# A change to a kernel

A Trainium2 kernel in raw Bass. Each change is traced through the code before it is run; then its result is given, and at the end why.

## The inputs

From the reference program:

~~~python
D_MODEL = 1024
BATCH = 1
SEQ = 512
DEPTH = 1
GRID_W = 64
CTX_LEN = 256
D_FF = 2816
MACARON_WEIGHT = 0.5
S5_WIDTH = 512
S5_GROUP = 16
S5_GROUPS = S5_WIDTH // S5_GROUP
S5_STATE = 64
GLA_HEADS = 4
GLA_DK = 64
GLA_DV = 128
GLA_KEY = GLA_HEADS * GLA_DK
GLA_VAL = GLA_HEADS * GLA_DV
GLA_GATE_RANK = 16
GLA_GATE_NORM = 16.0
GLA_CHUNK = 64
N_DIR = 2
N_BRANCH = 2
N_MOD = 9
RMS_EPS = 1e-6
D_IN = S5_WIDTH + 2 * GLA_KEY + 2 * GLA_VAL + N_DIR * GLA_GATE_RANK + N_BRANCH * D_MODEL
kernel_name = 'hybrid_s5_gla_macaron_dit_layer'
f32 = jnp.float32
~~~

The reference program's inputs, by name, type and shape:

~~~text
x: float32 [1, 512, 1024]
c: float32 [1, 1024]
ctx: float32 [1, 256, 1024]
c_ctx: float32 [1024]
ada_w: float32 [1, 1024, 9216]
ada_b: float32 [1, 9216]
ffn1_norm: float32 [1, 1024]
ffn1_w_gate: float32 [1, 1024, 2816]
ffn1_w_up: float32 [1, 1024, 2816]
ffn1_w_down: float32 [1, 2816, 1024]
mix_norm: float32 [1, 1024]
w_in: float32 [1, 1024, 4128]
s5_lambda_re: float32 [1, 2, 32, 64]
s5_lambda_im: float32 [1, 2, 32, 64]
s5_log_dt: float32 [1, 2, 32]
s5_b_re: float32 [1, 2, 32, 64, 16]
s5_b_im: float32 [1, 2, 32, 64, 16]
s5_c_re: float32 [1, 2, 32, 16, 64]
s5_c_im: float32 [1, 2, 32, 16, 64]
s5_d: float32 [1, 512]
s5_glu_w: float32 [1, 512, 512]
s5_glu_b: float32 [1, 512]
s5_out: float32 [1, 512, 1024]
gla_gate_up: float32 [1, 2, 16, 256]
gla_gate_b: float32 [1, 2, 256]
gla_norm: float32 [1, 512]
gla_out: float32 [1, 512, 1024]
w_o: float32 [1, 1024, 1024]
ffn2_norm: float32 [1, 1024]
ffn2_w_gate: float32 [1, 1024, 2816]
ffn2_w_up: float32 [1, 1024, 2816]
ffn2_w_down: float32 [1, 2816, 1024]
final_norm: float32 [1024]
~~~

## The kernel

This version passes the check below. Parts that the changes do not touch are left out, as marked.

~~~python
from contextlib import ExitStack
import math
import numpy as np
import concourse.bass as bass
from concourse import mybir
F32 = mybir.dt.float32
F32R = mybir.dt.float32r
I32 = mybir.dt.int32
ALU = mybir.AluOpType
ACT = mybir.ActivationFunctionType
AX = mybir.AxisListType
P = 128
D = 1024
KD = D // P
FF = 2816
NL, NC = 512, 256
NT = NL + NC
# ... lines 18 to 22 left out
CH = 8
NCH = NT // CH
# ... lines 25 to 28 left out
RANK = 16
# ... lines 30 to 40 left out
class Seg:
    def __init__(self, jobs, tiles, side, late=False):
        self.jobs, self.step = jobs, 2 if side else 1
        self.down0 = 2 * tiles * self.step
        self.count = self.down0 + (2 * KD if late else KD)
    def gu(self, v):
        return self.jobs + v * self.step
    def side(self, v):
# ... lines 49 to 55 left out
        self.reps, self.tiles, self.side, self.segs, self.units, self.jobs = reps, tiles, side, segs, units, jobs
        self.late = late
# ... lines 58 to 61 left out
def _parts(spec):
    parts, segs, units, jobs = [], 0, 0, 0
    for reps, tiles, side, late in spec:
        p = Part(reps, tiles, side, late, segs, units, jobs)
        parts.append(p)
        segs, units, jobs = segs + reps, units + reps * p.useg, jobs + reps * p.jseg
# ... lines 68 to 107 left out
UNIT, JOB = {}, {}
# ... lines 109 to 129 left out
NADA = 9 * KD
# ... lines 131 to 183 left out
    for name, count, jobs in (("k", 2, JOB["k"]), ("q0", 1, JOB["q0"]), ("glr", 1, JOB["glr"]), ("q1", 1, JOB["q1"]), ("v", 4, JOB["v"]),
                              ("ga", 8, JOB["ga"]), ("wo", 4, JOB["wo"])):
# ... lines 186 to 213 left out
def build(nc, a, out):
# ... lines 215 to 218 left out
    u_scr = nc.dram_tensor("u_scr", [CH, GC, G, NCH], F32).ap()
# ... lines 220 to 237 left out
    h_hi = place("h_hi", [P, KD, NT], F32R)
    h_lo = place("h_lo", [P, KD, NT], F32R)
# ... lines 240 to 244 left out
    mod = place("mod", [P, NADA, 2], F32)
    amul = place("amul", [P, 3, KD, 2], F32)
# ... lines 247 to 264 left out
    gu = place("gu", [P, 2, NT], F32)
# ... lines 266 to 291 left out
    glr = mix("glr", [4 * RANK, NT])
# ... lines 293 to 395 left out
    ps = nc.alloc_psum_tensor("ps", [P, 8, 512], F32)
    def lat(j):
        return ps[:, 2 * (j % 4), :]
    def ctx_(j):
        return ps[:, 2 * (j % 4) + 1, :]
# ... lines 401 to 413 left out
    def two(t, b):
        return t[:, 2 * b:2 * b + 2, :]
    def lam_p(c):
        return ps[:, 2 * c + 1, :].rearrange("p (k g) -> p k g", g=DG)
    def scan_part(c, shape):
# ... lines 419 to 424 stand in the diff
        return lat(j)[:, c0:c0 + 2 * KD].rearrange("p (t v) -> p t v", v=2)
    def ada_vec(g, v):
        return ada_acc[:, v + ada_acc0(g), :]
    def ada_sum_cols(j):
        return lat(j)[:, ADA_COL:ADA_COL + 2 * KD]
    def ada_late(j):
        return ctx_(j)[:, 0:2 * KD].rearrange("p (t v) -> p t v", v=2)
# ... lines 432 to 442 stand in the diff
        return ctx_(JOB["glr"] + 1)[:, 0:NC]
    def rows_lat():
        return ctx_(JOB["q1"])[:, NC:NC + 4]
    def rows_ctx():
        return ctx_(JOB["q1"])[:, NC + 4:NC + 6]
    def rstd_lat():
        return ctx_(JOB["q0"])
    def rstd_ctx():
        return ctx_(JOB["q1"])[:, 0:NC]
    with ExitStack() as es:
        def sem(name):
            return es.enter_context(nc.semaphore(name))
# ... lines 455 to 476 left out
        root_ok = sem("root_ok")
        root_inv = sem("root_inv")
        shift_ok = sem("shift_ok")
        silu_c = sem("silu_c")
        cols_ok = sem("cols_ok")
# ... lines 482 to 487 stand in the diff
        rows_half_ok = [sem("rows_half0"), sem("rows_half1")]
        root_half_ok = [sem("root_half0"), sem("root_half1")]
        rstd_half_ok = [sem("rstd_half0"), sem("rstd_half1")]
        spread_half_ok = [sem("spread_half0"), sem("spread_half1")]
        sqb_ok = sem("sqb_ok")
        ssqb_ok = sem("ssqb_ok")
        xnb_ok = sem("xnb_ok")
        hb_hi_ok = sem("hb_hi_ok")
# ... lines 496 to 507 left out
        h_hi_ok = sem("h_hi_ok")
# ... lines 509 to 603 left out
        def _(sp):
            def unit(n, src, view):
                s = n % 4 if isinstance(n, int) else None
                sp.wait_ge(w_split, n + 1)
                sp.dma_start(view, src).then_inc(w_here[s], 16)
# ... lines 609 to 626 left out
            def s5_batch(i):
                sp.wait_ge(s5_in_used, i + 1)
                gs = bass.ds(i * 8, 8)
                for d in range(NDIR):
                    for q, name in enumerate(("s5_b_re", "s5_b_im")):
                        src = a[name][0, d, gs].rearrange("g p c -> p g c")
                        sp.dma_start(bm[64 * q:64 * q + 64, d, :, :], src).then_inc(s5_in, 16)
                        sp.dma_start(bms[64 - 64 * q:128 - 64 * q, d, :, :], src).then_inc(s5_in, 16)
# ... lines 635 to 637 left out
            def ffn(first, pre, parts, with_ada):
# ... lines 639 to 641 left out
                def seg(part, i):
                    tiles = part.tiles
                    u0 = first + part.units
# ... lines 645 to 704 left out
            for q in range(4):
                for p in (2 * q, 2 * q + 1):
                    was_read(sp, GJ["u", p])
                for g in range(8):
                    dst = u_scr[:, :, 8 * q + g, :].rearrange("t c n -> c t n")
                    sp.dma_start(dst, u_t[GC * g:GC * g + GC, q, :, :]).then_inc(u_out, 16)
# ... lines 711 to 783 left out
            for t in range(4):
                for ready, c in ((out_low, slice(0, 512)), (out_high, slice(512, D))):
                    sp.wait_ge(ready, t + 1)
# ... lines 787 to 789 left out
        def _(pool):
# ... lines 791 to 798 left out
            def parts(s, cols, made):
                pool.tensor_scalar(w_hi[:, s, 0:cols], w_raw[:, s, 0:cols], 1.0, 1.0, ALU.mult, ALU.mult)\
                    .then_inc(hi_made, 1)
                pool.wait_ge(hi_made, made)
                pool.tensor_tensor(w_lo[:, s, 0:cols], w_raw[:, s, 0:cols], w_hi[:, s, 0:cols].bitcast(F32),
                                   ALU.subtract).then_inc(w_split, 1)
# ... lines 805 to 808 left out
            def split_low_rank(n):
# ... lines 810 to 812 left out
                src = w_raw[:, s, 0:c].rearrange("p (k c) -> p k c", k=KD)
                hi = w_hi[:, s, 0:c].rearrange("p (k c) -> p k c", k=KD)
                side = w_lo[:, s, 0:2 * c].rearrange("p (k h c) -> p h k c", k=KD, h=2)
                pool.tensor_scalar(hi, src, 1.0, 1.0, ALU.mult, ALU.mult).then_inc(hi_made, 1)
                pool.tensor_scalar(side[:, 1, :, :], src, 1.0, 1.0, ALU.mult, ALU.mult)
                pool.wait_ge(hi_made, n + 1)
                pool.tensor_tensor(side[:, 0, :, :], src, hi.bitcast(F32), ALU.subtract).then_inc(w_split, 1)
            def ffn(units, jobs, parts_, fresh):
                def seg(part, i):
                    js = Seg(jobs + part.jobs, part.tiles, part.side)
# ... lines 823 to 858 left out
            for b, (kind, n, i) in enumerate(BLOCKS):
# ... lines 860 to 862 left out
                if kind == "down":
                    src, hi, lo = raw_down(n, i), down_half(w_hi, b), down_half(w_lo, b)
                else:
                    src, hi, lo = block_source(n, i), half_of(w_hi, b), half_of(w_lo, b)
                pool.tensor_tensor(lo, src, hi.bitcast(F32), ALU.subtract).then_inc(block_lo, 1)
        @block.tensor
        def _(pe):
            def split_mm(terms):
                last = None
                first = True
                for n, term in enumerate(terms):
# ... lines 874 to 876 left out
                    sh, sl, moving = term
# ... lines 878 to 883 left out
            def wv(s, k, c):
                return [w[:, s, 0:k * c].rearrange("p (k c) -> p k c", k=k) for w in (w_hi, w_lo)]
# ... lines 886 to 988 left out
            def sum_rows(o, tiles, added):
                pe.wait_ge(*added)
                for c, t in enumerate(tiles):
                    last = pe.matmul(o[:, c:c + 1], ssq[:, P * t:P * t + P], ones[:, 0:1], start=True, stop=True)
                last.then_inc(rows_done, 1)
            def spread(o, tiles, made):
                pe.wait_ge(*made)
                for c, t in enumerate(tiles):
# ... lines 997 to 1003 left out
                last.then_inc(rows_half_ok[h], 1)
            def half_spread(h):
                pe.wait_ge(rstd_half_ok[h], 1)
                for t in range(2):
                    last = pe.matmul(rstd_half(h)[:, P * t:P * t + P], root[:, 2 * h + t:2 * h + t + 1].to_broadcast([P, P]), ident[:, :],
# ... lines 1009 to 1030 stand in the diff
                        half_spread(1)
# ... lines 1032 to 1038 stand in the diff
                    tiles = part.tiles
                    u0 = units + part.units
                    un = i * part.useg + u0
                    js = Seg(jobs + part.jobs, tiles, part.side, part.late)
                    def slot_free(j):
                        pe.wait_ge(slot_read[j % 4], j // 4 + i * (part.jseg // 4))
                    joint = 2 if two and part.segs + i == 0 else 0
                    for v in range(joint):
# ... lines 1047 to 1060 stand in the diff
                        if not two and part.segs + i == 0 and v < 3:
                            if v == 0:
                                first_jobs(un, js.jobs)
                            continue
                        s, j = (u0 + v) % 4, js.gu(v)
# ... lines 1066 to 1069 left out
                        wh, wl = wv(s, KD, P)
                        terms = []
                        for k in range(KD):
                            if v == 0 and part.segs == 0:
                                terms.append((h_ok, KD * norms + k + 1))
                            if two:
                                mv = [(h_hi[:, k, 384 * q:384 * q + 384], h_lo[:, k, 384 * q:384 * q + 384],
                                       (lat, ctx_)[q](j)[:, 0:384]) for q in range(2)]
                            else:
                                mv = [(h_hi[:, k, 0:NL], h_lo[:, k, 0:NL], lat(j))]
                            terms.append((wh[:, k, :], wl[:, k, :], mv))
# ... lines 1081 to 1094 left out
                    def down_step(e, k):
# ... lines 1096 to 1101 left out
                        wh, wl = wv((u0 + 2 * tiles + v) % 4, tiles, 256)
# ... lines 1103 to 1111 left out
                    def lat_step(e, k):
# ... lines 1113 to 1118 left out
                        wh, wl = wv((u0 + 2 * tiles + v) % 4, tiles, P * part.per_down)
# ... lines 1120 to 1125 left out
                    def ctx_step(e):
                        j = js.down_ctx(e)
                        slot_free(j)
                        wh, wl = wv((u0 + 2 * tiles + e // part.per_down) % 4, tiles, P * part.per_down)
# ... lines 1130 to 1156 left out
            def tall_terms(name, q, j, toks, c=P):
                n = UNIT[name] + q
                wh, wl = wv(n % 4, KD, c)
# ... lines 1160 to 1170 left out
            def input_part(p):
                q, j = p // 2, GJ["u", p]
                n, c = UNIT["u"] + q, slice(NL, NT) if p % 2 else slice(0, NL)
# ... lines 1174 to 1176 left out
                wh, wl = wv(n % 4, KD, P)
                split_mm([(wh[:, k, :], wl[:, k, :], [(h_hi[:, k, c], h_lo[:, k, c], lat(j)[:, 0:c.stop - c.start])])
                          for k in range(KD)]).then_inc(job_done, 1)
            def latents(name, q, j, c, k0, k1):
                wh, wl = wv((UNIT[name] + q) % 4, KD, c)
                for k in range(k0, k1):
                    for r, (st, h) in enumerate(((wl, h_hi), (wh, h_lo), (wh, h_hi))):
                        last = pe.matmul(lat(j)[0:c, :], st[:, k, :], h[:, k, 0:NL], start=(k == 0 and r == 0),
                                         stop=(k == KD - 1 and r == 2))
                return last
            def contexts(name, q, j, c):
                wh, wl = wv((UNIT[name] + q) % 4, KD, c)
                for k in range(KD):
                    pe.wait_ge(hc_ok, k + 1)
                    for r, (st, h) in enumerate(((wl, h_hi), (wh, h_lo), (wh, h_hi))):
                        last = pe.matmul(ctx_(j)[0:c, 0:NC], st[:, k, :], h[:, k, NL:NT], start=(k == 0 and r == 0),
# ... lines 1193 to 1213 stand in the diff
            latents("k", 0, JOB["k"], P, 0, KD)
            spread(rstd_ctx(), range(4, 6), (rstdc_ok, 1))
            pe.wait_ge(w_split, UNIT["k"] + 6)
            wait_read(pe, JOB["k"] + 1)
            latents("k", 1, JOB["k"] + 1, P, 0, KD)
            for k in range(KD):
                pe.wait_ge(hc_ok, k + 1)
                last = low_rank(k, ctx_(JOB["glr"])[0:4 * RANK, 0:NC], slice(NL, NT))
# ... lines 1222 to 1224 left out
            def gate_logits(p):
# ... lines 1226 to 1228 left out
                for q in range(2):
                    last = pe.matmul((lat, ctx_)[q](j)[:, 0:384], gate_up[:, d, P * ti:P * ti + P],
                                     glr[:, 384 * q:384 * q + 384], start=True, stop=True)
                last.then_inc(job_done, 1)
            pe.wait_ge(small_in, 16 * (SMALL + 4))
            was_read(pe, JOB["glr"])
# ... lines 1235 to 1368 left out
            def out_product(name, i, j, yh, yl, ready=None):
# ... lines 1370 to 1372 left out
                wh, wl = wv(n % 4, 4, 256)
# ... lines 1374 to 1394 left out
            def out_job(q, j, c):
# ... lines 1396 to 1398 left out
                wh, wl = wv(n % 4, KD, P)
# ... lines 1400 to 1421 left out
            def block_product(q, i, bank, opens, closes):
# ... lines 1423 to 1427 left out
                wh, wl = (half_of(w, b).rearrange("p (k c) -> p k c", c=P) for w in (w_hi, w_lo))
# ... lines 1429 to 1467 left out
            def down(m):
                banks, f = DOWN_BANKS[m], 2 * (m % 2)
                pe.wait_ge(gated_lo, 4 * m + 4)
                for e in range(KD):
# ... lines 1472 to 1482 left out
                    wh, wl = down_half(w_hi, b), down_half(w_lo, b)
# ... lines 1484 to 1505 left out
        def _(act):
# ... lines 1507 to 1514 left out
            for name, n in rows:
                src = a[name]
                while len(src.shape) > 1:
                    src = src.rearrange("a b -> (a b)") if len(src.shape) == 2 else src.rearrange("a b c -> (a b c)")
                act.dma_start(vecs[r0:r0 + n, :], src.rearrange("(r p) -> r p", p=P)).then_inc(vec_in, 16)
# ... lines 1520 to 1536 left out
            act.activation(vt[:, :], lat(j)[:, 0:P], ACT.Copy).then_inc(slot_read[j % 4], 1)
# ... lines 1538 to 1544 left out
            act.activation(root[:, :], root[:, :], ACT.Sqrt, bias=eps[:, :], scale=1.0 / D).then_inc(root_ok, 1)
# ... lines 1546 to 1553 left out
            act.activation(ada_row[:, 0, 0:512], lat(j)[0:2, :], ACT.Copy).then_inc(row_ok, 1)
            def s5_trig():
# ... lines 1556 to 1559 left out
                act.activation(s5t[:, 11, :], s5t[:, 10, :], ACT.Sin, bias=halfpi[:, :], scale=-1.0).then_inc(s5_act, 1)
# ... lines 1561 to 1575 left out
            def norm(q, j, n):
# ... lines 1577 to 1591 left out
                for k in range(KD):
                    act.wait_ge(xn_ok, KD * q + k + 1)
                    act.activation(h_hi[:, k, 0:n], gu[:, k % 2, 0:n], ACT.Identity, bias=mod[:, 24 * q + k, 0:1])\
                        .then_inc(h_hi_ok, 1)
# ... lines 1596 to 1599 left out
            def fold_copies(g):
# ... lines 1601 to 1606 left out
                act.activation(fold_sb[64:P, 0:w], other[0:64, 0:w], ACT.Copy).then_inc(fold_copied, 1)
# ... lines 1608 to 1614 left out
            def ffn(jobs, parts, n, act_base, blocks_of_h=None, tile_hi=None):
                def seg(part, i):
                    js = Seg(jobs + part.jobs, part.tiles, part.side)
                    g = ADA_START + part.segs + i
                    for f in range(part.tiles):
                        jg, ju = js.gu(2 * f), js.gu(2 * f + 1)
                        dst, src = silu[:, f % 2, 0:n], lat(jg)
                        if n == NT:
                            dst, src = dst.rearrange("p (b c) -> p b c", b=2), both(jg, 384)
                        act.wait_ge(job_done, (jg + 1) + i * part.jseg)
                        act.activation(dst, src, ACT.Silu).then_inc(slot_read[jg % 4], 1)
# ... lines 1626 to 1628 left out
                        if part.side:
                            j = js.side(2 * f)
                            act.wait_ge(job_done, (j + 1) + i * part.jseg)
                            s5_side(i, f, j)
                            s5_out(i, f, (slot_read[j % 4], (j // 4 + 1) + i * (part.jseg // 4)))
                        dst, src = act_hi[:, f, 0:n], lat(ju)
                        if n == NT:
# ... lines 1636 to 1641 stand in the diff
                            blocks_of_h(f)
                        if n == NT and part.segs == 0 and f == 0:
                            s5_trig()
                        if part.side and f % 2:
                            act.wait_ge(k_ok, i * 2 + (f // 2 + 1))
# ... lines 1647 to 1657 left out
            for k in range(KD):
                for c, v in ((slice(0, NL), 0), (slice(NL, NT), 1)):
                    ins = act.activation(h_hi[:, k, c], scaled[:, k, c], ACT.Identity, bias=mod[:, k, v:v + 1])
                ins.then_inc(h_hi_ok, 1)
# ... lines 1662 to 1671 left out
            act.activation(root[:, 0:4], rows_lat(), ACT.Sqrt, bias=eps[:, :], scale=1.0 / D).then_inc(root_lat, 1)
# ... lines 1673 to 1680 left out
            for k in range(KD):
                act.wait_ge(xn_ok, KD + k + 1)
                act.activation(h_hi[:, k, 0:NL], gu[:, k % 2, 0:NL], ACT.Identity, bias=mod[:, 24 + k, 0:1])\
                    .then_inc(h_hi_ok, 1)
# ... lines 1685 to 1687 left out
            act.activation(root[:, 4:6], rows_ctx(), ACT.Sqrt, bias=eps[:, :], scale=1.0 / D).then_inc(root_ctx, 1)
# ... lines 1689 to 1706 left out
            for d in range(2):
                for r in (RANK * d, RANK * (2 + d)):
                    act.dma_start(gate_up[r:r + RANK, d, :], a["gla_gate_up"][0, d]).then_inc(small_in, 16)
# ... lines 1710 to 1712 left out
            def softplus(p):
# ... lines 1714 to 1717 left out
                link(act.activation(g[:, :].rearrange("p (b c) -> p b c", b=2), both(GJ["z", p], 384), ACT.Abs,
                                    bias=vt[:, 124 + 2 * (p % 2) + p // 2:125 + 2 * (p % 2) + p // 2]))
                link(act.activation(g[:, :], g[:, :], ACT.Exp, scale=-1.0))
                act.activation(g[:, :], g[:, :], ACT.Ln, bias=ones[:, 0:1]).then_inc(z_a, 1)
# ... lines 1722 to 1729 left out
            def take_v(t):
                j = JOB["vt"] + t
                is_done(act, j)
                act.activation(v_sb[:, t, :], lat(j), ACT.Copy).then_inc(slot_read[j % 4], 1)
# ... lines 1734 to 1739 left out
            def take_u(p):
# ... lines 1741 to 1744 left out
                act.activation(u_t[:, q, :, c], by_place[:, ::-1, :], ACT.Copy).then_inc(slot_read[j % 4], 1)
# ... lines 1746 to 1786 left out
            act.activation(r_sb[:, 0, :], lat(GJ["r", 0]), ACT.Copy).then_inc(slot_read[GJ["r", 0] % 4], 1)
# ... lines 1788 to 1806 left out
            for name, b, j in CHUNK_JOBS:
# ... lines 1808 to 1812 left out
                elif name == "r":
                    if b == 3:
                        act.wait_ge(o_rs, 1)
                        act.activation(oms[:, :], oms[:, :], ACT.Sqrt, bias=eps[:, :], scale=1.0 / DV).then_inc(o_rs, 1)
                    act.activation(r_sb[:, b, :], lat(j), ACT.Silu).then_inc(slot_read[j % 4], 1)
                else:
                    src = lat(j)[:, 0:4 * NCH].rearrange("p (g c) -> p c g", g=4)
# ... lines 1820 to 1824 left out
                    act.activation(xs[:, 0:nctx, dgs], ctxs, ACT.Copy).then_inc(slot_read[j % 4], 1)
# ... lines 1826 to 1829 left out
            for c in range(4):
                was_read(act, CJ["ybt", c])
                act.activation(yb_hi[:, c, :], r_sb[:, c, :], ACT.Copy).then_inc(ybh_ok, 1)
# ... lines 1833 to 1840 left out
            for c in range(4):
# ... lines 1842 to 1845 left out
                src = turned(c).rearrange("p (t k) -> p t k", t=CH)
                act.activation(token_order(y_hi[:, c, :]), src, ACT.Copy)
                act.activation(token_order(y32[:, c, :]), src, ACT.Copy).then_inc(yh_ok, 1)
            def gated(c):
                act.wait_ge(ya_ok, c + 1)
                act.activation(ya_hi[:, c, :], lat(MJ["glu", c]), ACT.Copy).then_inc(yah_ok, 1)
            for c in range(4):
                j = MJ["glu", c]
                is_done(act, j)
                act.activation(lat(j), lat(j), ACT.Sigmoid, bias=vt[:, 120 + c:121 + c]).then_inc(glu_sig, 1)
# ... lines 1856 to 1858 left out
            for t in range(KD):
                act.wait_ge(m32_ok, t + 1)
                act.activation(m_hi[:, t, :], lat(JOB["ma"] + t), ACT.Copy).then_inc(mh_ok, 1)
            def wo_square(k):
# ... lines 1863 to 1865 left out
                c = slice(0, NL) if k < 4 else HALF[0]
# ... lines 1867 to 1871 left out
                act.activation(silu[:, k % 2, HALF[1]], x[:, 4 + k, HALF[1]], ACT.Square).then_inc(sqb_ok, 1)
            def root_half(h):
                act.wait_ge(rows_half_ok[h], 1)
                act.activation(root[:, 2 * h:2 * h + 2], rows_half(h), ACT.Sqrt, bias=eps[:, :], scale=1.0 / D)\
                    .then_inc(root_half_ok[h], 1)
# ... lines 1877 to 1883 stand in the diff
                wo_square(k)
            root_half(0)
            act.wait_ge(cols_ok, 3)
            wo_square_b(0)
            wo_square_b(1)
# ... lines 1889 to 1897 left out
            def copy_h(n):
                if n == 0:
                    act.wait_ge(hb_ok, KD)
                for b in range(2):
                    act.activation(odd_bank(1 - n, b), two(h_hi[:, HK * n:HK * n + HK, HT:2 * HT], b).bitcast(F32), ACT.Copy)                        .then_inc(h_copied, 1)
            def tile_hi(t):
                for b in range(2):
                    act.wait_ge(t_made, 2 * t + b + 1)
                    act.activation(two(t_hi(T_ORDER[t]), b), odd_bank(T_BANKS[t], b), ACT.Copy).then_inc(t_hi_ok, 1)
# ... lines 1907 to 1911 left out
            ffn(JOB["ffn2"], PARTS2, NL, FF // P, blocks_of_h, tile_hi)
            def copy_a21(q):
# ... lines 1914 to 1919 left out
                act.activation(ps[:, 3, :], raw_block(q, 1, 0), ACT.Copy).then_inc(a21_copied, 1)
# ... lines 1921 to 1924 left out
            def prepare(b):
# ... lines 1926 to 1929 left out
                if kind == "down":
                    raw_here(act, stage_unit("down", n) + i // 2)
                    act.activation(down_half(w_hi, b), raw_down(n, i), ACT.Copy).then_inc(block_hi, 1)
                else:
# ... lines 1934 to 1937 left out
                    act.activation(half_of(w_hi, b), block_source(n, i), ACT.Copy).then_inc(block_hi, 1)
            def group(q):
                m = q // 2
                def part(i, bank):
                    product_done(act, q, i)
                    if i == 0 and q >= 2:
                        act.wait_ge(quarter_ok, 3 * q - 3)
                    act.activation(part_sb[:, q % 2, i, :], bank_of(q, bank), ACT.Copy).then_inc(part_ok, 1)
                def quarter(n):
                    t, h, src = quarters_of(q)[n]
                    c = slice(HT * h, HT * h + HT)
                    if q % 2 == 0:
# ... lines 1950 to 1955 left out
                        act.activation(silu[:, t, c], src, ACT.Silu).then_inc(silu_ok, 1)
                    else:
                        act.wait_ge(gated_ok, 4 * m + n + 1)
                        act.activation(act_hi[:, 2 * (m % 2) + t, c], src, ACT.Copy).then_inc(gated_hi, 1)
# ... lines 1960 to 1982 left out
            for t in range(4):
                j = JOB["out"] + t
                is_done(act, j)
                act.activation(out_sb[:, t, 0:512], ctx_(j), ACT.Copy, scale=root[:, t:t + 1]).then_inc(out_low, 1)
        @block.vector
        def _(dve):
# ... lines 1989 to 1993 left out
            TT, TS, STT = dve.tensor_tensor, dve.tensor_scalar, dve.scalar_tensor_tensor
# ... lines 1995 to 2092 left out
            def s5_c(i, h):
# ... lines 2094 to 2100 left out
                TT(o, o, ptmp[:, :, :, :], ALU.subtract).then_inc(bp_ok, 1)
            def s5_lags(i, h, j, read):
                src = lat(j)[0:GC, :].rearrange("p (g t c) -> p g t c", g=4, c=GC)
                if h % 2 == 0:
                    dve.wait_ge(k_out, i * 32 + (16 * (h // 2) + 16))
                    dve.tensor_copy(kf[:, :, 7:15, :], src).then_inc(slot_read[j % 4], 1)
# ... lines 2107 to 2109 left out
                TT(kf[:, :, 7, :], src[:, :, 7, :], kf[:, :, 7, :], ALU.add).then_inc(slot_read[j % 4], 1)
# ... lines 2111 to 2115 left out
            def ada_add(g, k):
# ... lines 2117 to 2119 left out
                for v in range(ada_vecs(g)):
# ... lines 2121 to 2123 left out
                    else:
                        dve.wait_ge(acc_ok, ada_added(g, k - 1) + v + 1)
                        STT(acc, tile, cs[:, k, v:v + 1], acc, ALU.mult, ALU.add).then_inc(acc_ok, 1)
# ... lines 2127 to 2171 left out
            def norm(q, n):
# ... lines 2173 to 2186 left out
                for k in range(KD):
# ... lines 2188 to 2190 left out
                    dve.wait_ge(h_hi_ok, KD * q + k + 1)
# ... lines 2192 to 2195 left out
            def tiles_of_h(f_):
                def h_part(part, k, h, b):
                    return two((h_hi, h_lo)[part][:, HK * k:HK * k + HK, HT * h:HT * h + HT], b).bitcast(F32)
                def low(t):
                    for b in range(2):
                        dve.wait_ge(t_hi_ok, 2 * t + b + 1)
                        TT(two(t_lo(T_ORDER[t]), b), odd_bank(T_BANKS[t], b), two(t_hi(T_ORDER[t]), b).bitcast(F32), ALU.subtract)                            .then_inc(t_ok, 1)
# ... lines 2203 to 2239 left out
            def weight_sums(q):
# ... lines 2241 to 2249 left out
                TT(s3, a11, a21, ALU.subtract).then_inc(sum_ok, 1)
                TT(s1, a21, a22, ALU.add).then_inc(sum_ok, 1)
                dve.wait_ge(sum_ok, 4 * q + 2)
                TT(s2, s1, a11, ALU.subtract).then_inc(sum_ok, 1)
                dve.wait_ge(sum_ok, 4 * q + 3)
                TT(s4, a12, s2, ALU.subtract).then_inc(sum_ok, 1)
# ... lines 2256 to 2258 left out
            def low_ahead(b):
                if b < len(BLOCKS) and by_dve(*BLOCKS[b]):
                    _, q, i = BLOCKS[b]
                    dve.wait_ge(block_hi, b + 1)
                    TT(half_of(w_lo, b), sum_of(q, PRODUCTS[i]), half_of(w_hi, b).bitcast(F32), ALU.subtract).then_inc(sum_lo, 1)
            def st_group(q):
                m, up = q // 2, q % 2
                bank_a, bank_b, bank_c = (bank_of(q, n) for n in "abc")
                s1, s7, s2 = (part_sb[:, q % 2, n, :] for n in range(3))
                def gated(n):
# ... lines 2269 to 2274 left out
                    STT(val, val, 0.5, silu[:, t, HT * h:HT * h + HT], ALU.mult, ALU.mult).then_inc(gated_ok, 1)
                def low(n):
# ... lines 2277 to 2279 left out
                    TT(act_lo[:, f, c], val, act_hi[:, f, c].bitcast(F32), ALU.subtract).then_inc(gated_lo, 1)
# ... lines 2281 to 2326 left out
            def ffn(jobs, parts, n, q, act_base):
                def seg(part, i):
                    tiles = part.tiles
                    js = Seg(jobs + part.jobs, tiles, part.side, part.late)
# ... lines 2331 to 2339 left out
                    for f_ in range(tiles):
                        jg, ju = js.gu(2 * f_), js.gu(2 * f_ + 1)
                        if part.side and f_ == 0:
                            s5_input(i)
                            s5_b(i, 0)
                        if part.side:
                            if f_ == 0:
                                read(js.side(0))
                                dve.sem_inc(s5_in_used, 1)
                            s5_c(i, f_)
                        read(jg)
                        done(ju)
                        hi, lo, sl, up = act_hi[:, f_, 0:n], act_lo[:, f_, 0:n], silu[:, f_ % 2, 0:n], lat(ju)
                        if n == NT:
                            hi, lo, sl = (t.rearrange("p (b c) -> p b c", b=2) for t in (hi, lo, sl))
                            up = both(ju, 384)
                        if q == 0 and ada_summed(nth) and f_ == (0 if nth else tiles - 1):
                            if is_folded(ada_summed(nth)):
                                sums_bias(ada_sum_cols(ju), ada_summed(nth))
                            else:
# ... lines 2360 to 2366 stand in the diff
                        dve.wait_ge(act_lo_ok, i * SEG + (a0 + f_ + 1))
                        dve.sem_inc(slot_read[ju % 4], 1)
                        if nth == 0 and q:
                            for k in range(*((0, 2), (3, 6), (7, 8), (8, 8))[f_]):
                                ada_add(ADA_MIX + 1, k)
                            tiles_of_h(f_)
                            for k in ((2,), (6,), (), ())[f_]:
                                ada_add(ADA_MIX + 1, k)
                        if q == 0 and part.segs == 0:
                            if f_ == 1:
                                for k in range(5, KD):
                                    ada_add(ADA_START, k)
                            if f_ == 2:
                                s5_powers()
                        if part.side:
                            j = js.side(2 * f_ + 1)
                            if f_ + 1 < SEG:
                                s5_b(i, f_ + 1)
                            done(j)
                            s5_lags(i, f_, j, lambda: read(j))
                        if ada_here_now:
                            for e in ((0,), (1, 2), (3, 4), (5, 6))[f_]:
# ... lines 2389 to 2444 left out
            def square_sum(k, part, whole, sq, made, done):
                dve.wait_ge(made, k + 1)
# ... lines 2447 to 2455 left out
            def mixer_scaled(k):
                if k >= 2:
                    dve.wait_ge(h_ok, KD + k - 1)
                STT(gu[:, k % 2, 0:NL], x[:, k, 0:NL], amul[:, 1, k, 0:1], rstd_lat(), ALU.mult, ALU.mult).then_inc(xn_ok, 1)
            def mixer_low(k):
                dve.wait_ge(xn_ok, KD + k + 1)
                dve.wait_ge(h_hi_ok, KD + k + 1)
                STT(h_lo[:, k, 0:NL], gu[:, k % 2, 0:NL], mod[:, 24 + k, 0:1], h_hi[:, k, 0:NL].bitcast(F32),
                    ALU.add, ALU.subtract).then_inc(h_ok, 1)
            def norm_mixer():
# ... lines 2466 to 2475 left out
                def xn_ctx(k):
                    if k >= 2:
                        dve.wait_ge(hc_ok, k - 1)
                    STT(gu[:, k % 2, c], x[:, k, c], amul[:, 1, k, 1:2], rstd_ctx(), ALU.mult, ALU.mult).then_inc(xnc_ok, 1)
                xn_ctx(0)
                for k in range(KD):
# ... lines 2482 to 2485 left out
                    STT(h_lo[:, k, c], gu[:, k % 2, c], mod[:, 24 + k, 1:2], h_hi[:, k, c].bitcast(F32),
                        ALU.add, ALU.subtract).then_inc(hc_ok, 1)
# ... lines 2488 to 2513 left out
            dve.tensor_copy(ada_row[:, 0, 512:D], ctx_(j)[0:2, :]).then_inc(row_half_ok, 1)
# ... lines 2515 to 2522 left out
            for k in range(KD):
                dve.wait_ge(h_hi_ok, k + 1)
# ... lines 2525 to 2533 left out
            def cumulate(p):
# ... lines 2535 to 2548 left out
                TT(g_d[:, :].rearrange("p (c t) -> p c t", t=LC), gv[:, :, last:last + 1].to_broadcast([P, 12, LC]),
                   gv, ALU.subtract).then_inc(z_d, 1)
# ... lines 2551 to 2645 left out
            def advance(cur, prev, k, shape):
# ... lines 2647 to 2649 left out
                def part(c, r):
                    v = scan_part(c, shape)[r]
                    if len(shape) == 3:
                        v = v.rearrange("p (a b) g -> p a b g", a=shape[0])
                    return v
# ... lines 2655 to 2659 left out
                TT(part(1, slice(*low)), rows(prev, high), rows(c_im, high), ALU.mult).then_inc(scan_step, 1)
                TT(part(1, slice(*high)), rows(prev, low), rows(c_im, low), ALU.mult).then_inc(scan_step, 1)
# ... lines 2662 to 2687 left out
            def yb_low(c):
                dve.wait_ge(ybh_ok, c + 1)
                TT(yb_lo[:, c, :], r_sb[:, c, :], yb_hi[:, c, :].bitcast(F32), ALU.subtract).then_inc(yb_ok, 1)
# ... lines 2691 to 2699 left out
            for c in range(4):
                dve.wait_ge(yh_ok, c + 1)
                TT(y_lo[:, c, :].rearrange("p (k t) -> p t k", t=CH), turned(c).rearrange("p (t k) -> p t k", t=CH),
                   y_hi[:, c, :].bitcast(F32).rearrange("p (k t) -> p t k", t=CH), ALU.subtract).then_inc(yl_ok, 1)
# ... lines 2704 to 2708 left out
            def ya_low(c):
                j = MJ["glu", c]
                dve.wait_ge(yah_ok, c + 1)
                TT(ya_lo[:, c, :], lat(j), ya_hi[:, c, :].bitcast(F32), ALU.subtract).then_inc(slot_read[j % 4], 1)
# ... lines 2713 to 2721 left out
            def m_low(t):
                dve.wait_ge(mh_ok, t + 1)
                j = JOB["ma"] + t
                TT(m_lo[:, t, :], lat(j), m_hi[:, t, :].bitcast(F32), ALU.subtract).then_inc(m_ok, 1)
# ... lines 2726 to 2748 left out
            def sum_a(k):
                c = slice(0, NL) if k < 4 else HALF[0]
# ... lines 2751 to 2766 left out
                r = root[:, 2 * h:2 * h + 2]
                dve.reciprocal(r, r).then_inc(rstd_half_ok[h], 1)
            def xn_half(h, k):
                c, made, low = HALF[h], (xn_ok, xnb_ok)[h], ((h_ok, 2 * KD), (hb_ok, 0))[h]
                if k == 0:
# ... lines 2772 to 2783 stand in the diff
                if k:
                    sum_a(k - 1)
                for e in ((0, 1), (2, 3), (4, 5), (6, 7), (), (), (), ())[k]:
                    ada_add(ADA_MIX, e)
            sum_a(KD - 1)
# ... lines 2789 to 2846 left out
~~~

## The check

Each version is built for the chip and then run in the instruction-level simulator with its race detector on. The run must end, and the outputs must be finite and agree with the reference within bounds. A version can fail by a data race, a semaphore race, a deadlock, NaN or inf, wrong values, a read of memory that it has not written, or a refusal by the build. The simulator fills memory that was never written with NaN and refuses most reads of bytes that still belong to an earlier tile.

## Change 1, to the kernel above

~~~diff
--- before.py
+++ after.py
@@ -419,6 +419,12 @@
         return ps[:, 5 + 2 * c, 0:int(np.prod(shape))].rearrange("p (k g) -> p k g", g=DG)
     def turned(c):
         return (lat, ctx_)[c % 2](MJ["yt", c // 2])
+    def in_halves(part, f, n):
+        return f == part.tiles - 1 and (part.late if n == NT else True)
+    def first_half(t, n):
+        return t[:, 0, :] if n == NT else t[:, 0:NL // 2]
+    def second_half(t, n):
+        return t[:, 1, :] if n == NT else t[:, NL // 2:NL]
     def both(j, n):
         return ps[:, 2 * (j % 4):2 * (j % 4) + 2, 0:n]
     def ada_cols(j, c0=0):
@@ -432,11 +438,13 @@
     ADA_COL = 384
     HALF = [slice(0, NL // 2), slice(NL // 2, NL)]
     def rows_half(h):
-        return ctx_(JOB["ffn2"] + 2)[:, 2 * h:2 * h + 2]
+        return ctx_(JOB["ffn2"] + 3 * h)[:, NL // 2:NL // 2 + 2]
     def ssq_half(c):
         return ctx_(JOB["ffn2"] + 3)[:, c]
     def rstd_half(h):
-        return ctx_(JOB["ffn2"] + h)[:, 0:NL // 2]
+        return ctx_(JOB["ffn2"] + 3 * h)[:, 0:NL // 2]
+    def xn_tile(k):
+        return ctx_(JOB["ffn2"] + 1 + k % 2)[:, 0:NL // 2]
     def ssq_lat():
         return ctx_(JOB["glr"])
     def ssq_ctx():
@@ -482,6 +490,8 @@
         gu_ok = sem("gu_ok")
         act_hi_ok = sem("act_hi_ok")
         act_lo_ok = sem("act_lo_ok")
+        gu_half_ok = sem("gu_half_ok")
+        act_half_ok = sem("act_half_ok")
         sq_ok = sem("sq_ok")
         ssq_ok = sem("ssq_ok")
         rstd_ok = sem("rstd_ok")
@@ -1009,22 +1019,28 @@
                                      start=True, stop=True)
                 last.then_inc(spread_half_ok[h], 1)
             def first_jobs(units, jobs):
-                def part(v, k, c):
+                def part_hi(v, k, c):
                     wh, wl = wv((units + v) % 4, KD, P)
-                    for r, (st, h) in enumerate(((wl, h_hi), (wh, h_lo), (wh, h_hi))):
-                        last = pe.matmul(lat(jobs + v)[:, c], st[:, k, :], h[:, k, c], start=(k == 0 and r == 0),
-                                         stop=(k == KD - 1 and r == 2))
+                    for r, st in enumerate((wl, wh)):
+                        pe.matmul(lat(jobs + v)[:, c], st[:, k, :], h_hi[:, k, c], start=(k == 0 and r == 0), stop=False)
+                def part_lo(v, k, c):
+                    wh = wv((units + v) % 4, KD, P)[0]
+                    last = pe.matmul(lat(jobs + v)[:, c], wh[:, k, :], h_lo[:, k, c], start=False, stop=(k == KD - 1))
                     if k == KD - 1 and c is HALF[1]:
                         last.then_inc(job_done, 1)
                 for h, c in enumerate(HALF):
+                    rounded = (h_hi_ok, 2 * KD) if h == 0 else (hb_hi_ok, 0)
                     ready = (h_ok, 2 * KD) if h == 0 else (hb_ok, 0)
                     for k in range(KD):
-                        pe.wait_ge(ready[0], ready[1] + k + 1)
+                        pe.wait_ge(rounded[0], rounded[1] + k + 1)
                         for v in range(2):
                             if k == 0 and h == 0:
                                 pe.wait_ge(w_split, units + v + 5)
                                 wait_read(pe, jobs + v)
-                            part(v, k, c)
+                            part_hi(v, k, c)
+                        pe.wait_ge(ready[0], ready[1] + k + 1)
+                        for v in range(2):
+                            part_lo(v, k, c)
                         if h == 0 and k == 6:
                             half_rows(1, (ssqb_ok, 4))
                     if h == 0:
@@ -1032,7 +1048,8 @@
                         pe.wait_ge(w_split, units + 7)
                         wait_read(pe, jobs + 2)
                     for k in range(KD):
-                        part(2, k, c)
+                        part_hi(2, k, c)
+                        part_lo(2, k, c)
             def ffn(units, jobs, parts, n, norms, act_base):
                 two = n == NT
                 def seg(part, i):
@@ -1047,14 +1064,19 @@
                         pe.wait_ge(w_split, un + (v + 5))
                         slot_free(js.gu(v))
                     for k in range(KD if joint else 0):
+                        pe.wait_ge(h_hi_ok, KD * norms + k + 1)
+                        for v in range(joint):
+                            wh, wl = wv((u0 + v) % 4, KD, P)
+                            for r, st in enumerate((wl, wh)):
+                                for q in range(2):
+                                    pe.matmul((lat, ctx_)[q](js.gu(v))[:, 0:384], st[:, k, :],
+                                              h_hi[:, k, 384 * q:384 * q + 384], start=(k == 0 and r == 0), stop=False)
                         pe.wait_ge(h_ok, KD * norms + k + 1)
                         for v in range(joint):
-                            wh, wl = wv((u0 + v) % 4, KD, P)
-                            for r, (st, h) in enumerate(((wl, h_hi), (wh, h_lo), (wh, h_hi))):
-                                for q in range(2):
-                                    last = pe.matmul((lat, ctx_)[q](js.gu(v))[:, 0:384], st[:, k, :],
-                                                     h[:, k, 384 * q:384 * q + 384], start=(k == 0 and r == 0),
-                                                     stop=(k == KD - 1 and r == 2))
+                            wh = wv((u0 + v) % 4, KD, P)[0]
+                            for q in range(2):
+                                last = pe.matmul((lat, ctx_)[q](js.gu(v))[:, 0:384], wh[:, k, :],
+                                                 h_lo[:, k, 384 * q:384 * q + 384], start=False, stop=(k == KD - 1))
                             if k == KD - 1:
                                 last.then_inc(job_done, 1)
                     for v in range(joint, 2 * tiles):
@@ -1193,21 +1215,31 @@
                                          stop=(k == KD - 1 and r == 2))
                 last.then_inc(job_done, 1)
             def low_rank(k, o, c):
-                s = UNIT["glr"] % 4
-                wh, side = wv(s, KD, 2 * RANK)[0], wv(s, KD, 4 * RANK)[1]
+                low_rank_hi(k, o, c)
+                return low_rank_lo(k, o, c)
+            def low_rank_hi(k, o, c):
+                side = wv(UNIT["glr"] % 4, KD, 4 * RANK)[1]
                 pe.matmul(o, side[:, k, :], h_hi[:, k, c], start=(k == 0), stop=(k == KD - 1), skip_group_check=True)
+            def low_rank_lo(k, o, c):
+                wh = wv(UNIT["glr"] % 4, KD, 2 * RANK)[0]
                 return pe.matmul(o[0:2 * RANK, :], wh[:, k, :], h_lo[:, k, c], start=False, stop=(k == KD - 1),
                                  skip_group_check=True)
             for name in ("q0", "q1", "glr"):
                 pe.wait_ge(w_split, UNIT[name] + 5)
                 wait_read(pe, JOB[name])
             for k in range(KD):
+                pe.wait_ge(h_hi_ok, KD + k + 1)
+                for name in ("q0", "q1"):
+                    for r, st in enumerate(wv(UNIT[name] % 4, KD, P)):
+                        pe.matmul(lat(JOB[name]), st[:, k, :], h_hi[:, k, 0:NL], start=(k == 0 and r == 0), stop=False)
+                low_rank_hi(k, lat(JOB["glr"])[0:4 * RANK, :], slice(0, NL))
                 pe.wait_ge(h_ok, KD + k + 1)
                 for name in ("q0", "q1"):
-                    last = latents(name, 0, JOB[name], P, k, k + 1)
+                    last = pe.matmul(lat(JOB[name]), wv(UNIT[name] % 4, KD, P)[0][:, k, :], h_lo[:, k, 0:NL], start=False,
+                                     stop=(k == KD - 1))
                     if k == KD - 1:
                         last.then_inc(job_done, 1)
-                low_rank(k, lat(JOB["glr"])[0:4 * RANK, :], slice(0, NL))
+                low_rank_lo(k, lat(JOB["glr"])[0:4 * RANK, :], slice(0, NL))
             pe.wait_ge(w_split, UNIT["k"] + 5)
             wait_read(pe, JOB["k"])
             sum_rows(rows_ctx(), range(4, 6), (ssqc_ok, KD))
@@ -1636,6 +1668,10 @@
                             dst, src = dst.rearrange("p (b c) -> p b c", b=2), both(ju, 384)
                         if blocks_of_h and f == SEG - 1:
                             tile_hi(1)
+                        if in_halves(part, f, n):
+                            act.wait_ge(gu_half_ok, 1 if n == NT else 2)
+                            act.activation(*(first_half(t, n) for t in (dst, src)), ACT.Copy).then_inc(act_half_ok, 1)
+                            dst, src = (second_half(t, n) for t in (dst, src))
                         act.wait_ge(gu_ok, i * SEG + (act_base + part.segs * SEG + f + 1))
                         act.activation(dst, src, ACT.Copy).then_inc(act_hi_ok, 1)
                         if blocks_of_h:
@@ -1877,7 +1913,7 @@
             def hi_half(h, k):
                 c = HALF[h]
                 act.wait_ge((xn_ok, xnb_ok)[h], (2 * KD, 0)[h] + k + 1)
-                act.activation(h_hi[:, k, c], gu[:, k % 2, c], ACT.Identity, bias=mod[:, 48 + k, 0:1])\
+                act.activation(h_hi[:, k, c], xn_tile(k), ACT.Identity, bias=mod[:, 48 + k, 0:1])\
                     .then_inc((h_hi_ok, hb_hi_ok)[h], 1)
             act.activation(oms[:, 0:1], eps[:, :], ACT.Sqrt)
             for k in range(KD):
@@ -2360,7 +2396,17 @@
                                 ada_bias(ada_cols(ju, ADA_COL), ada_summed(nth))
                         if q and nth == 0 and f_ == tiles - 1:
                             ada_bias(ada_late(ju), ADA_MIX + 1)
-                        STT(up, up, 0.5, sl, ALU.mult, ALU.mult).then_inc(gu_ok, 1)
+                        if in_halves(part, f_, n):
+                            up_a, sl_a = first_half(up, n), first_half(sl, n)
+                            STT(up_a, up_a, 0.5, sl_a, ALU.mult, ALU.mult).then_inc(gu_half_ok, 1)
+                            up_b, sl_b = second_half(up, n), second_half(sl, n)
+                            STT(up_b, up_b, 0.5, sl_b, ALU.mult, ALU.mult).then_inc(gu_ok, 1)
+                            dve.wait_ge(gu_half_ok, 1 if n == NT else 2)
+                            dve.wait_ge(act_half_ok, 1 if n == NT else 2)
+                            TT(first_half(lo, n), up_a, first_half(hi, n).bitcast(F32), ALU.subtract)
+                            hi, lo, up = second_half(hi, n), second_half(lo, n), up_b
+                        else:
+                            STT(up, up, 0.5, sl, ALU.mult, ALU.mult).then_inc(gu_ok, 1)
                         dve.wait_ge(gu_ok, i * SEG + (a0 + f_ + 1))
                         dve.wait_ge(act_hi_ok, i * SEG + (a0 + f_ + 1))
                         TT(lo, up, hi.bitcast(F32), ALU.subtract).then_inc(act_lo_ok, 1)
@@ -2772,12 +2818,12 @@
                     dve.wait_ge(spread_half_ok[h], 1)
                 if k >= 2:
                     dve.wait_ge(low[0], low[1] + k - 1)
-                STT(gu[:, k % 2, c], x[:, k, c], amul[:, 2, k, 0:1], rstd_half(h), ALU.mult, ALU.mult).then_inc(made, 1)
+                STT(xn_tile(k), x[:, k, c], amul[:, 2, k, 0:1], rstd_half(h), ALU.mult, ALU.mult).then_inc(made, 1)
             def low_half(h, k):
                 c, done = HALF[h], ((xn_ok, h_hi_ok, 2 * KD), (xnb_ok, hb_hi_ok, 0))[h]
                 dve.wait_ge(done[0], done[2] + k + 1)
                 dve.wait_ge(done[1], done[2] + k + 1)
-                STT(h_lo[:, k, c], gu[:, k % 2, c], mod[:, 48 + k, 0:1], h_hi[:, k, c].bitcast(F32),
+                STT(h_lo[:, k, c], xn_tile(k), mod[:, 48 + k, 0:1], h_hi[:, k, c].bitcast(F32),
                     ALU.add, ALU.subtract).then_inc((h_ok, hb_ok)[h], 1)
             for k in range(KD):
                 wo_add(k)
~~~

### Trace

1. Hunks in order.
- Helpers `in_halves`, `first_half`, `second_half`.
- PSUM places: `rows_half(h)` and `rstd_half(h)` move to `ctx_(ffn2 + 3h)`; new `xn_tile(k)` in `ctx_(ffn2 + 1 + k % 2)`, columns 0:256.
- New semaphores `gu_half_ok`, `act_half_ok`.
- `first_jobs`: split into `part_hi` and `part_lo`, waits on `h_hi_ok`/`hb_hi_ok`, then `h_ok`/`hb_ok`.
- Joint loop of PE `ffn`: same split, `h_hi_ok` first.
- `low_rank`, q0, q1: same split.
- ACT `ffn`: half copy.
- `hi_half` reads `xn_tile(k)`.
- DVE `ffn`: half STT and half TT.
- `xn_half` writes and `low_half` reads `xn_tile(k)`.

2. Banks, with J = JOB["ffn2"] and ctx slots counted from J modulo 4. Slot 0: `rstd_half(0)` 0:256, `rows_half(0)` 256:258. Slot 1: `xn_tile` for even k. Slot 2: `xn_tile` for odd k. Slot 3: `rstd_half(1)` 0:256, `rows_half(1)` 256:258, and `ssq_half(c)`. `first_jobs` writes only `lat` banks, which are even; these are odd. No overlap with the accumulations.

3. Does `ssq_half` clash with the new tenants of slot 3? `ssq_half(c)` takes columns c of slot 3: 0:512 for k < 4 and HALF[0] afterwards, by the `c` printed in `sum_a` and `wo_square`. Its users are left out (lines 2751 to 2766). `half_rows(1, (ssqb_ok, 4))` writes columns 256:258 of slot 3 after `ssqb_ok` reaches 4. `wo_square_b` writes `silu[:, k % 2, HALF[1]]`, so the second-half squares go through SBUF. `half_rows(1)` is issued at h = 0, k = 6, after `pe.wait_ge(h_ok, 23)`. DVE raises `h_ok` in `low_half(0, 6)`, which follows all `sum_a` calls in its queue, and `sum_a(KD - 1)` feeds `root_half(0)`, so the first-half squares were consumed long before. Whether the second-half sum still uses `ssq_half(HALF[1])` is in unprinted lines; the printed lines show no access to slot 3 at that time.

4. Slot 0, rows and rstd in one bank. The Trainium skill, page PSUM, states that two engines on one bank and quadrant collide even at different columns. Chain: PE rows, `rows_half_ok[0]`, ACT `root_half(0)`, `root_half_ok`, DVE reciprocal, `rstd_half_ok[0]`, PE `half_spread(0)` waits on it, `spread_half_ok[0]`, DVE `xn_half(0, 0)`. Each access follows the previous one's semaphore. `start=True` of the spread clears bits, not data, and no group is open there. Slot 3 for h = 1 repeats the chain. Previously `rows_half(1)` shared a bank with `rows_half(0)`; now PE's write at k = 6 avoids slot 0 and slots 1 and 2.

5. `xn_tile` traffic. DVE writes tile k, raising `xn_ok` to 16 + k + 1. ACT `hi_half` waits for that value, reads, raises `h_hi_ok`. `low_half` waits for both, reads, raises `h_ok`. `xn_half(0, k)` for k >= 2 waits `h_ok >= 16 + k - 1`: k = 2 needs 17, given by `low_half(0, 0)`; k = 7 needs 22, given by `low_half(0, 5)`. Same parity, so same bank, and ACT's read precedes that increment. ACT reading tile k+1 while DVE works on k or k+2 is the other bank.

6. The crossing between halves. Before, h = 0 and h = 1 used different columns of `gu`; now both use the same two tiles. `xn_half(1, 0)` waits only `spread_half_ok[1]`; `xn_half(1, 1)` waits for nothing. PE issues `half_spread(1)` under `if h == 0:` after the k loop, whose last trip waits `h_ok >= 24`. So the spread matmuls follow `low_half(0, 7)` and `h_hi_ok >= 24`; `spread_half_ok[1]` carries that order to DVE, and `xn_half(1, 1)` comes after that wait in DVE's queue. All h = 0 readers are finished. This also forces DVE to have issued all h = 0 work before `xn_half(1, 0)`, as in the passing version.

7. First write of `xn_tile` against earlier tenants. Slots 1 and 2 formerly received `rstd_half(1)` and `rows_half`, PE writes at about this stage. The first DVE write follows `spread_half_ok[0]`, after all `wo_add` work. Earlier tenants of these banks are left out. Later tenants: `odd_bank` in `copy_h` waits `hb_ok >= KD`, which follows `low_half(1, 7)` and thereby every read of the tiles. `ada_late(ju)` at the last tile comes after `done(ju)`, which follows `first_jobs` waiting on `hb_ok`.

8. Operands. `xn_half`: one PSUM tensor input, `rstd_half`, fp32 output to PSUM. `low_half`: one PSUM input, `h_hi` from SBUF. ACT reads PSUM and writes `h_hi` in SBUF. All are within the one-PSUM-input rule.

9. Accumulation flags. `first_jobs`: `start` at k = 0, r = 0 of `part_hi`, `stop` on the last `part_lo`; the h = 0 group is finished before h = 1 opens in the same bank. Products are wl·hi, wh·hi, wh·lo, the same three. q0/q1: `wv` yields (wh, wl), first is start; lo closes. `low_rank` keeps its two matmuls in order. `job_done` increments: v = 0, 1, then 2, unchanged; q0 then q1, unchanged.

10. New `h_hi_ok` waits. Norm 0 raises it to 1..8 on the second of two activations per k; the Trainium skill, page PSUM, gives ScalarE a strict FIFO queue, and DVE's line 2524 wait relies on the same increment. Joint wait is k + 1 with norms = 0. Mixer waits 8 + k + 1, matching `mixer_low`. `first_jobs` waits 16 + k + 1 and `hb_hi_ok` k + 1, matching `low_half`. PE reads `h_hi` beside DVE's read: no write.

11. Counts of `gu_half_ok`. The wait values are constants, 1 for ffn1 and 2 for ffn2, so `in_halves` must hold exactly once per ffn. For n = NT it needs `part.late`; for n = NL it holds for the last tile of every part in PARTS2 and every repetition. The specs are left out. The ffn2 code indexes four-entry tuples under `nth == 0 and q`, and the remaining work runs through `BLOCKS`, `group` and `down(m)`; with 22 tiles, one segment of four leaves 18, which `down(m)` takes in pairs. That is consistent with one segment. `Seg.count` with `late` and `down_ctx` fits a final ffn1 segment only. The printed lines show no second trip.

12. Bank use of the halves. For n = NT the halves are two banks, lat and ctx: ACT reads lat after `gu_half_ok` while DVE writes ctx. No clash. For n = NL, `first_half` and `second_half` are columns 0:256 and 256:512 of the one bank `lat(ju)`. DVE issues `STT(up_a...)` raising `gu_half_ok` to 2, then at once `STT(up_b, up_b, ...)`, which reads and writes that bank. ACT waits `gu_half_ok >= 2` and reads `lat(ju)[:, 0:256]`. Nothing orders ACT's read against the `up_b` instruction: `gu_ok` is waited only afterwards. Likewise DVE's `TT(first_half(lo), up_a, ...)` after `act_half_ok` reads the bank while ACT, past `gu_ok`, copies the second half. Both pairs cover all 128 partitions. The Trainium skill, page PSUM, states that ScalarE and VectorE on one bank and quadrant collide at disjoint columns, reads against reads included.

13. Does `tile_hi(1)` close it? It precedes the half copy when `f == SEG - 1` and waits `t_made`, raised in `tiles_of_h` of an earlier tile, before these STTs. It gives no order against `up_b`, and the second pair is independent of it.

14. Weighing. Steps 2 to 11 close on printed lines or rest on omitted ones. Step 12 leaves two unordered ACT/DVE pairs in one PSUM bank in ffn2's last tile, present on every schedule as a missing order. The bytes are disjoint, so a byte-level detector would not object; the bank rule does. Forecast: a PSUM bank conflict.

Verdict before the run: it fails with a data race (chance of passing: 42 in 100).

### Result

The version failed with a data race.

~~~text
PsumBankConflict: PSUM bank conflict (core 0): Activation READ(ps) and the earlier DVE WRITE(ps) both use PSUM bank 2, partitions 0-31, and nothing orders them: the earlier instruction is DVE instruction #980 and engine Activation is only synchronized with DVE instructions through #979.
Prior Instruction I-14644 : DVE TensorScalarPtr out=[dt.float32@ps_set+1280:[[4096, 128], [1, 256]]] in=[dt.float32@ps_set+1280:[[4096, 128], [1, 256]], 0.5, dt.float32@silu_75_set+1024:[[1536, 128], [1, 256]]] op0=AluOpType.mult reverse0=False op1=AluOpType.mult reverse1=False apply_transpose=False is_tensor_scalar_addr=False is_scalar_tensor_tensor=True is_tensor_tensor_scan=False negate_second_output=False  update:S[gu_ok]++1
Current Instruction I-11705 : ACT Activation wait:S[gu_half_ok]>=2 out=[dt.float32r@act_hi_73_set+2304:[[3072, 128], [1, 256]]] in=[dt.float32@ps_set+1024:[[4096, 128], [1, 256]], 0, 1, 0] func=ActivationFunctionType.Copy  update:S[act_half_ok]++1
~~~

## Trying a fix

Step 12 found it: ACT waits `gu_half_ok>=2` and reads bank 2 beside DVE #980, `up_b`, while ACT knows DVE through #979. Its second pair, DVE's first-half TT against ACT's second copy, needs curing too. Putting `up_a` in `ctx_(ju)` separates both.

~~~diff
--- before.py
+++ after.py
@@ -426,4 +426,6 @@
     def second_half(t, n):
         return t[:, 1, :] if n == NT else t[:, NL // 2:NL]
+    def up_first(j, up, n):
+        return first_half(up, n) if n == NT else ctx_(j)[:, NL // 2:NL]
     def both(j, n):
         return ps[:, 2 * (j % 4):2 * (j % 4) + 2, 0:n]
@@ -1671,5 +1673,5 @@
                         if in_halves(part, f, n):
                             act.wait_ge(gu_half_ok, 1 if n == NT else 2)
-                            act.activation(*(first_half(t, n) for t in (dst, src)), ACT.Copy).then_inc(act_half_ok, 1)
+                            act.activation(first_half(dst, n), up_first(ju, src, n), ACT.Copy).then_inc(act_half_ok, 1)
                             dst, src = (second_half(t, n) for t in (dst, src))
                         act.wait_ge(gu_ok, i * SEG + (act_base + part.segs * SEG + f + 1))
@@ -2398,6 +2400,6 @@
                             ada_bias(ada_late(ju), ADA_MIX + 1)
                         if in_halves(part, f_, n):
-                            up_a, sl_a = first_half(up, n), first_half(sl, n)
-                            STT(up_a, up_a, 0.5, sl_a, ALU.mult, ALU.mult).then_inc(gu_half_ok, 1)
+                            up_a, sl_a = up_first(ju, up, n), first_half(sl, n)
+                            STT(up_a, first_half(up, n), 0.5, sl_a, ALU.mult, ALU.mult).then_inc(gu_half_ok, 1)
                             up_b, sl_b = second_half(up, n), second_half(sl, n)
                             STT(up_b, up_b, 0.5, sl_b, ALU.mult, ALU.mult).then_inc(gu_ok, 1)
~~~

ACT's first copy and DVE's first TT now use bank 3, while `up_b` and ACT's second copy use bank 2, so both pairs part; the counts stay. The risk is another tenant of bank 3. `ada_late(ju)` takes its columns 0:16 at this tile and is read before the STT, so whole-bank tiles of `odd_bank` are likely gone, but the lines that place them and the later TensorE waits are left out. Chance of passing: 73 in 100.

The patched version failed with a data race.

~~~text
RaceCondition: Single-core race (core 0)
WRITE(ps) without proper synchronization with prior op READ(ps) which is Activation instruction #482, but this WRITE is only synchronized with Activation instructions through #479.
Prior Instruction I-11705 : ACT Activation wait:S[gu_half_ok]>=2 out=[dt.float32r@act_hi_73_set+2304:[[3072, 128], [1, 256]]] in=[dt.float32@ps_set+1792:[[4096, 128], [1, 256]], 0, 1, 0] func=ActivationFunctionType.Copy  update:S[act_half_ok]++1
Current Instruction I-11709 : ACT Activation out=[dt.float32@ps_set+1536:[[4096, 128], [1, 512]]] in=[dt.float32@h_hi_52_set+4864:[[6144, 128], [768, 2], [1, 256]], 0, 1, 0] func=ActivationFunctionType.Copy  update:S[h_copied]++1
~~~

### A second try, on top of the first

The bank conflict of the first try is gone, and a missing order on its new place shows: the patch fell short. ACT #482 is the half copy, now reading ps elements 1792:2048, which is bank 3. I-11709, the `copy_h` activation that raises `h_copied`, writes elements 1536:2048, the same whole bank. ACT knows its own instructions only through #479, since its `gu_ok` wait stands on a DVE instruction issued before DVE waited for `act_half_ok`. DVE's first-half TT also reads bank 3, and that write is unordered after it too. ACT therefore has to wait for `act_lo_ok` of this tile before `blocks_of_h(f)`: DVE raises it after waiting for `act_half_ok` and after the first TT in its queue.

~~~diff
--- before.py
+++ after.py
@@ -1677,4 +1677,6 @@
                         act.wait_ge(gu_ok, i * SEG + (act_base + part.segs * SEG + f + 1))
                         act.activation(dst, src, ACT.Copy).then_inc(act_hi_ok, 1)
+                        if n == NL and in_halves(part, f, n):
+                            act.wait_ge(act_lo_ok, i * SEG + (act_base + part.segs * SEG + f + 1))
                         if blocks_of_h:
                             blocks_of_h(f)
~~~

The wait covers both bank 3 readers, the ACT half copy and DVE's first TT, before `copy_h` overwrites them. Its count has the form of the `gu_ok` wait, which DVE matches for `act_lo_ok`. No cycle arises: DVE needs only the two copies already issued by ACT to raise it. What remains is another left-out user of bank 3, though later users likely follow `h_copied` or `act_lo_ok`. Chance of passing: 84 in 100.

The patched version passed the check.

The run confirms the order in the simulator; the patched version was not run on a chip. The patch cures both bank 2 pairs and keeps the split. The `act_lo_ok` wait also holds `copy_h` until the second-half TT is done, which bank 3 does not need, so that overlap is given up; an increment on the first TT would suffice. That bank 3 was free at this tile was a guess at left-out lines.

## Why change 1 failed

The rule comes from the Trainium skill, page PSUM — Partial Sum Buffer: two engines on one bank and 32-partition quadrant collide even at disjoint columns. Before the change one copy waited on `gu_ok`, raised by one `STT(up, up, ...)`, and one TT followed `act_hi_ok`.

The second fault was a write after reads. Queue order on ScalarE did not satisfy the race detector for its own earlier read, and nothing ordered the write after VectorE's read; a wait has to cover both.

By that page an overlap on a chip ends with status 1004 and wrong or dropped data (not run).

The trace in hindsight. Step 12 decided it and named the reported pair; the message does not reach its second pair. Step 2 is false in "`first_jobs` writes only `lat` banks": it also calls `half_rows(1, ...)` and `half_spread(1)`, whose places lie in `ctx_(JOB["ffn2"] + 3)`, as steps 3 and 6 treat them.

Steps 3, 7, 11 and 13 rested on left-out lines. The wait for 2 fits step 11's guess of one split in the second `ffn`. The patched version keeps the `xn_tile`, `rows_half` and split-matmul edits, and its pass supports steps 3 to 10 for the simulator only. Step 14's doubt is settled: the first message comes from a check by bank and partitions, beside the race check on bytes that gave the second.

To carry over. When a PSUM tile is split so that ScalarE reads one half while VectorE works on the other, compute the bank of each half for every shape the code path takes. Column halves of one bank over the same partitions still need a semaphore between the two engines. When a half moves to another bank, order its new write after that bank's earlier users, those of other engines on the same partitions and those of its own engine on the same bytes, and order the next write to those bytes, and any other engine's next access to the same partitions of the bank, after every new reader.
